# Rework of the FFN norm, the deferred x1 operand sums, the weight-sum DMA schedule, the v-projection start and the output tail of the hybrid conv/attention/FFN block

A Trainium2 kernel in Tile, reviewed for correctness before it was run.

## The reference

~~~python
import jax, jax.numpy as jnp
from jax import lax
import numpy as np
D_MODEL = 1024
BATCH = 1
SEQ = 512
DEPTH = 1
CHUNK = 64
CONV_WIDTH = D_MODEL // 2
CONV_GROUPS = 8
CONV_K = 3
ATTN_HEADS = 8
HEAD_DIM = 64
ATTN_WIDTH = ATTN_HEADS * HEAD_DIM
N_BRANCH = 2
Q_BLOCK = 128
FFN_HIDDEN = 2816
FFN_CONV_K = 3
EPS = 1e-6
IN_SPLITS = (CONV_WIDTH, CONV_WIDTH, CONV_WIDTH, ATTN_WIDTH, ATTN_WIDTH, ATTN_WIDTH, ATTN_HEADS, N_BRANCH * D_MODEL)
IN_WIDTH = sum(IN_SPLITS)
kernel_name = "hybrid_gated_conv_fox_convffn"
def rms_norm(x, g):
    x32 = x.astype(jnp.float32)
    y = x32 * lax.rsqrt(jnp.mean(x32 * x32, axis=-1, keepdims=True) + EPS)
    return y.astype(x.dtype) * g
def causal_dwconv(x, w):
    K = w.shape[0]
    S = x.shape[1]
    xp = jnp.pad(x, ((0, 0), (K - 1, 0), (0, 0)))
    y = xp[:, K - 1:K - 1 + S, :] * w[K - 1]
    for k in range(K - 1):
        y = y + xp[:, k:k + S, :] * w[k]
    return y
def forgetting_attention(q, k, v, log_f):
    B, S, H, hd = q.shape
    scale = 1.0 / np.sqrt(hd).astype(np.float32)
    F = jnp.cumsum(log_f, axis=1).transpose(0, 2, 1)
    qh = q.transpose(0, 2, 1, 3).astype(jnp.float32) * scale
    kh = k.transpose(0, 2, 1, 3).astype(jnp.float32)
    vh = v.transpose(0, 2, 1, 3).astype(jnp.float32)
    nb = S // Q_BLOCK
    q_blocks = qh.reshape(B, H, nb, Q_BLOCK, hd).transpose(2, 0, 1, 3, 4)
    fq_blocks = F.reshape(B, H, nb, Q_BLOCK).transpose(2, 0, 1, 3)
    k_pos = jnp.arange(S)
    def one_block(args):
        q_blk, fq_blk, i = args
        q_pos = i * Q_BLOCK + jnp.arange(Q_BLOCK)
        s = jnp.einsum('bhqd,bhkd->bhqk', q_blk, kh) + fq_blk[..., None] - F[:, :, None, :]
        s = jnp.where(k_pos[None, :] <= q_pos[:, None], s, -jnp.inf)
        p = jax.nn.softmax(s, axis=-1)
        return jnp.einsum('bhqk,bhkd->bhqd', p, vh)
    o = lax.map(one_block, (q_blocks, fq_blocks, jnp.arange(nb)))
    o = o.transpose(1, 0, 3, 2, 4).reshape(B, S, H * hd)
    return o.astype(q.dtype)
def setup_inputs(seed: int = 0) -> dict:
    key = jax.random.key(seed)
    ks = jax.random.split(key, 16)
    f32 = jnp.float32
    L = DEPTH
    x = jax.random.normal(ks[0], (BATCH, SEQ, D_MODEL), f32)
    norm_mix_g = 1.0 + 0.02 * jax.random.normal(ks[1], (L, D_MODEL), f32)
    w_in = jax.random.normal(ks[2], (L, D_MODEL, IN_WIDTH), f32) * D_MODEL ** -0.5
    b_f = 2.0 + 0.5 * jax.random.normal(ks[3], (L, ATTN_HEADS), f32)
    b_gate = 0.02 * jax.random.normal(ks[4], (L, N_BRANCH * D_MODEL), f32)
    conv_mix_w = jax.random.normal(ks[5], (L, CONV_K, CONV_WIDTH), f32) * CONV_K ** -0.5
    w_out_conv = jax.random.normal(ks[6], (L, CONV_WIDTH, D_MODEL), f32) * CONV_WIDTH ** -0.5
    w_out_attn = jax.random.normal(ks[7], (L, ATTN_WIDTH, D_MODEL), f32) * ATTN_WIDTH ** -0.5
    w_o = jax.random.normal(ks[8], (L, D_MODEL, D_MODEL), f32) * D_MODEL ** -0.5
    norm_ffn_g = 1.0 + 0.02 * jax.random.normal(ks[9], (L, D_MODEL), f32)
    w_up = jax.random.normal(ks[10], (L, D_MODEL, 2 * FFN_HIDDEN), f32) * D_MODEL ** -0.5
    conv_ffn_w = jax.random.normal(ks[11], (L, FFN_CONV_K, 2 * FFN_HIDDEN), f32) * FFN_CONV_K ** -0.5
    w_down = jax.random.normal(ks[12], (L, FFN_HIDDEN, D_MODEL), f32) * FFN_HIDDEN ** -0.5
    norm_f_g = 1.0 + 0.02 * jax.random.normal(ks[13], (D_MODEL,), f32)
    return {"x": x, "norm_mix_g": norm_mix_g, "w_in": w_in, "b_f": b_f, "b_gate": b_gate,
            "conv_mix_w": conv_mix_w, "w_out_conv": w_out_conv, "w_out_attn": w_out_attn,
            "w_o": w_o, "norm_ffn_g": norm_ffn_g, "w_up": w_up, "conv_ffn_w": conv_ffn_w,
            "w_down": w_down, "norm_f_g": norm_f_g}
def reference(x, norm_mix_g, w_in, b_f, b_gate, conv_mix_w, w_out_conv, w_out_attn,
              w_o, norm_ffn_g, w_up, conv_ffn_w, w_down, norm_f_g):
    B, S, _ = x.shape
    split_idx = list(np.cumsum(IN_SPLITS)[:-1])
    for l in range(DEPTH):
        h = rms_norm(x, norm_mix_g[l])
        proj = h @ w_in[l]
        cb, cc, cin, q, k, v, f_logit, g_logit = jnp.split(proj, split_idx, axis=-1)
        u = causal_dwconv(cc * cin, conv_mix_w[l])
        y_conv = (cb * u) @ w_out_conv[l]
        log_f = jax.nn.log_sigmoid((f_logit + b_f[l]).astype(jnp.float32))
        o = forgetting_attention(q.reshape(B, S, ATTN_HEADS, HEAD_DIM),
                                 k.reshape(B, S, ATTN_HEADS, HEAD_DIM),
                                 v.reshape(B, S, ATTN_HEADS, HEAD_DIM), log_f)
        y_attn = o @ w_out_attn[l]
        gates = jax.nn.sigmoid(g_logit + b_gate[l])
        g_conv, g_attn = jnp.split(gates, 2, axis=-1)
        x = x + (g_conv * y_conv + g_attn * y_attn) @ w_o[l]
        h = rms_norm(x, norm_ffn_g[l])
        up = causal_dwconv(h @ w_up[l], conv_ffn_w[l])
        a, b = jnp.split(up, 2, axis=-1)
        x = x + (jax.nn.silu(a) * b) @ w_down[l]
    return rms_norm(x, norm_f_g)
_drawn_inputs = setup_inputs
def setup_inputs(seed=0):
    import zlib
    import numpy as np
    out = dict(_drawn_inputs(seed))
    spreads = {}
    factors = {'norm_mix_g': 2.673, 'b_gate': 8.0, 'norm_ffn_g': 11.562, 'norm_f_g': 7.506}
    for name, (base, spread) in spreads.items():
        noise = np.random.default_rng([zlib.crc32(name.encode()), seed]).standard_normal(out[name].shape)
        drawn = base * np.exp(spread * noise) if base else spread * noise
        out[name] = __import__('jax').numpy.asarray(drawn.astype(out[name].dtype))
    for name, factor in factors.items():
        out[name] = (out[name] * factor).astype(out[name].dtype)
    return out
~~~

## The kernel before

This version passed the check below.

Parts that the change does not touch are left out, as marked.

~~~python
from contextlib import ExitStack
import concourse.bass as bass
import concourse.tile as tile
from concourse import mybir
from concourse.masks import make_identity
from concourse._compat import with_exitstack
F32 = mybir.dt.float32
F32R = mybir.dt.float32r
AF = mybir.ActivationFunctionType
ALU = mybir.AluOpType
P = 128
D = 1024
S = 512
KB = D // P
NT = S // P
H = 8
HD = 64
CW = 512
FFN = 2816
NP = FFN // P
EPS = 1e-6
AHEAD = 4
LOOK = 7
NRAW = AHEAD + 1
NWARM = 7
NPP = 4
NCT = 5
BIG = 1e30
PADL, PADR = 16, 120
G1, G2, GF, BG, CM, CF, BF = 0, 8, 16, 24, 40, 52, 184
ME, MO = 185, 186
NV = 187
VW = 4 * HD + H
PADW = {"h": 32, "l": 16}
PHASES = ((0, 12), (12, NP))
NG = 42
NF = 7
STEPS = (
# ... lines 39 to 42 left out
        ((1, 6), (1, 7)), ((1, 8), (1, 9)), ((1, 10),),
    ),
)
HELD = 2
GS = 2
NFF = len(STEPS[0]) + len(STEPS[1])
UPS = (1, 6)
NUP = NFF + 2 * (8 - GS)
PLAIN = [(m, k) for m in (6, 7) for k in range(*PHASES[1])]
PCUTS = (0, 4, 12, 20)
@with_exitstack
def block_kernel(ctx, tc, xT, vecs, wv, win, wmix, wo, wup, wst, wdp, outT):
    nc = tc.nc
    PSUM = bass.MemoryType.PSUM
    cp = ctx.enter_context(tc.tile_pool(name="cp", bufs=1))
    wp = ctx.enter_context(tc.tile_pool(name="wp", bufs=2))
    ps = ctx.enter_context(tc.tile_pool(name="ps", bufs=1, space=PSUM))
    def keep(ins):
        return tc.keep_in_program_order(ins)
    def bank(i, name):
        return ps.tile([P, S], F32, tag=f"b{i}", name=name)
    def ring(*ids):
        st = [0]
        def f(name):
            st[0] += 1
            return bank(ids[(st[0] - 1) % len(ids)], name)
        return f
    vec = cp.tile([P, NV], F32, tag="vec", name="vec")
    def col(i):
        return vec[:, i : i + 1]
    ident = cp.tile([P, P], F32, tag="ident", name="ident")
    make_identity(nc, ident)
    ones = cp.tile([P, P], F32, tag="ones", name="ones")
    nc.vector.memset(ones, 1.0)
    tbl = cp.tile([4 * H, 1], F32, tag="tbl", name="tbl")
    nc.scalar.activation(tbl, ones[: 4 * H, :1], AF.Exp)
    warm = bank(7, "warm")
    for i in range(NWARM):
# ... lines 81 to 87 left out
    dsp = ctx.enter_context(tc.tile_pool(name="dsp", bufs=1, space=bass.MemoryType.DRAM))
    sums = {}
    groups = [[NFF + 2 * j, NFF + 2 * j + 1] for j in range(KB - GS)]
    ngate = len(groups)
    groups += [[NUP + 2 * j, NUP + 2 * j + 1] for j in range(len(UPS))]
    nup = len(groups)
    groups += [list(range(n, min(n + 2, NFF - 1))) for n in range(0, NFF - 1, 2)] + [[NFF - 1]]
    nstep = [len(d) for d in STEPS[0] + STEPS[1]] + [2] * (2 * (KB - GS) + 2 * len(UPS))
    todo = []
    def group(i):
        ns = groups[i]
        t = dsp.tile([P, len(ns), D], F32, tag=f"sum{i}", name=f"sum{i}")
        for k, n in enumerate(ns):
            sums[n] = t[:, k, :]
        w = wst[ns[0] : ns[-1] + 1].rearrange("n p c -> p n c")
        h = nstep[ns[0]]
        w, f = ((lambda a, b, z=z: z[:, :, a * h * P // 2 : b * h * P // 2]) for z in (w, t))
        def copy(dst, src):
            return lambda: keep(nc.sync.dma_start(dst, src))
        def add(dst, src):
            return lambda: keep(nc.gpsimd.dma_start(dst, src, accum_op=ALU.add))
        return [
            copy(f(0, 4), w(6, 10)),
            add(f(0, 4), w(0, 4)),
            copy(f(4, 6), f(0, 2)),
            add(f(4, 6), w(2, 4)),
            copy(f(6, 8), f(4, 6)),
            add(f(6, 8), w(4, 6)),
        ]
    for i0, i1 in ((0, ngate), (ngate, nup), (nup, len(groups))):
        for i in range(i0, i1, 4):
            todo += [op for ops in zip(*(group(x) for x in range(i, min(i + 4, i1)))) for op in ops]
    def tick():
        if todo:
            todo.pop(0)()
    def double(n):
        h = nstep[n]
        return [(f"P{n}", wst[n, :, : 3 * h * P], 3 * h * P), (f"F{n}", sums[n][:, : 4 * h * P], 4 * h * P)]
    def up_n(j):
        return [NUP + 2 * UPS.index(j) + d for d in range(2)]
    def gate_n(j):
        return [NFF + 2 * (j - GS) + d for d in range(2)]
    stream = [(f"v{kb}", wv[kb], S + H) for kb in range(KB)]
    stream += [wi(i) for i in early + late]
    for j in range(KB):
        if 0 < j < GS:
            stream += [wi(20 + j), wi(28 + j)]
        elif j:
            for n in gate_n(j):
                stream += double(n)
        stream.append((f"mix{j}", wmix[j], D))
    stream += [(f"wo{j}", wo[j], D) for j in range(KB)]
    n = 0
    for ph, (j0, j1) in enumerate(PHASES):
        for j in range(j0, j1):
            if j in UPS:
                for m in up_n(j):
                    stream += double(m)
# ... lines 146 to 161 left out
    def load(upto):
        for k in range(len(raws), min(upto, len(stream) - 1) + 1):
# ... lines 164 to 167 left out
            raw = wp.tile([P, D], F32, tag="raw", name=f"raw_{nm}", bufs=NRAW)
# ... lines 169 to 173 left out
            raws.append(raw[:, :ncol])
    def run_later(k, us):
        n = 0
        while n < len(later):
            if later[n][0] <= k and later[n][1] <= us + 0.1:
                us -= later[n][1]
                with after_split():
                    later.pop(n)[3]()
            elif later[n][0] <= k:
                return
            else:
                n += 1
    def flush(banks=None):
        while any(banks is None or set(w[2]) & set(banks) for w in later):
            with after_split():
                later.pop(0)[3]()
    def split(hl=None):
        k = len(parts)
        if k == len(stream):
            return
        nm, _, ncol = stream[k]
        load(k + (LOOK if k >= gs0 else AHEAD))
        if k >= gs0 and (nm[0] in "imwu" or nm[0] == "F" and int(nm[1:]) % 2):
            tick()
        if hl is None:
            hl = []
            for x in "hl":
                if k == 0:
                    wp.tile([P, PADW[x]], F32, tag=f"pad{x}", name=f"pad_{x}")
                hl.append(wp.tile([P, D], F32R, tag=f"w{x}", name=f"w{x}_{nm}", bufs=2)[:, :ncol])
        hi, lo = hl
        raw = raws[k]
        if k < 2:
            for cs in (slice(0, VW), slice(VW, S + H)) if k == 0 else (slice(0, S + H),):
                keep(nc.vector.tensor_copy(hi[:, cs], raw[:, cs]))
        else:
            ins = nc.scalar.activation(hi, raw, AF.Copy)
            order["hi"] = ins.ins
            if k < KB:
                keep(ins)
        ins = nc.vector.tensor_sub(lo, raw, hi.bitcast(F32))
        order["lo"] = ins.ins
        if k < KB:
            keep(ins)
        held[0] -= 1
        parts.append((hi, lo))
        run_later(k, 0.45 if nm[0] in "PF" and int(nm[1:]) >= NUP else {"u": 1.7, "P": 1.6, "F": 0.75, "d": 0}.get(nm[0], 3.5))
    def chunk(name, hl=None):
        k = chunk.n
        chunk.n += 1
        assert stream[k][0] == name
        if len(parts) == k:
            split(hl)
        return parts[k]
    chunk.n = 0
    halves = [slice(0, S // 2), slice(S // 2, S)]
    def mm3(out, wh, wl, xh, xl, start, stop):
        n = out.shape[-1]
        cut = [slice(a, a + 2 * P) for a in range(0, n, 2 * P)] if n > 2 * P else [slice(0, n)]
        trio = ((wh, xh), (wl, xh), (wh, xl))
        for i, (w, x) in enumerate(trio):
            for c, cs in enumerate(cut):
                keep(nc.tensor.matmul(
                    out[:, cs], w, x[:, cs],
                    start=start and i == 0 and c == 0,
                    stop=stop and i == 2 and c == len(cut) - 1,
                ))
    def passes(prods, lead):
        todo = []
        for a, b in ((0, lead), (lead, len(prods))):
# ... lines 244 to 255 left out
    ex = cp.tile([P, NT + 2], F32, tag="ex", name="ex")
# ... lines 257 to 259 left out
    PROD = (
        (1, 0, 2, 0), (2, 1, 0, 0), (6, 2, 0, 1), (0, 6, 1, 0), (3, 3, 1, 1), (5, 4, 2, 1), (4, 5, 3, 0),
    )
    def place_of(f, s_, h=2):
        c = h * (f % 3 if f < 6 else 3) + s_
        return slice(c * P, (c + 1) * P)
# ... lines 266 to 281 left out
    def rstd_col(sums, n, bc, name):
# ... lines 283 to 289 left out
        ms = cp.tile([P, NT], F32, tag="ms", name=f"ms_{name}", bufs=2)
        if n == 2:
            nc.scalar.activation(ms[:, :n], pc[:, :n], AF.Sqrt, bias=eps, scale=1.0 / D)
            rc = cp.tile([P, NT], F32, tag="rc", name=f"rc_{name}", bufs=2)
# ... lines 294 to 296 left out
        rc = cp.tile([P, NT], F32, tag="rc", name=f"rc_{name}", bufs=2)
        nc.gpsimd.tensor_tensor(rc[:, :n], ms[:, :n], ex[:, :n], op=ALU.pow)
        return rc
    def rstd_bc(rc, n, bb, name):
        pb = bank(bb, f"pb_{name}")
        for t in range(n):
# ... lines 303 to 307 left out
    def rstd_sb(pb, name):
        rb = cp.tile([P, S], F32, tag="rb", name=f"rb_{name}")
        nc.scalar.activation(rb, pb, AF.Copy)
        return rb
    xfp = ctx.enter_context(tc.tile_pool(name="xfp", bufs=1))
    xfp.tile([P, PADL], F32, tag="pad", name="pad_xf")
    xf = xfp.tile([P, 4 * KB, 2 * P], F32R, tag="xf", name="xf")
# ... lines 315 to 319 left out
    abp = ab.enter_context(tc.tile_pool(name="abp", bufs=1))
    oth = abp.tile([P, 4, S], F32R, tag="oth", name="oth")
    otl = abp.tile([P, 4, S], F32R, tag="otl", name="otl")
    ych = abp.tile([P, 4, S], F32R, tag="ych", name="ych")
    ycl = abp.tile([P, 4, S], F32R, tag="ycl", name="ycl")
    xqs = {}
    def x_load(q):
        xqs[q] = abp.tile([P, 2, S], F32, tag="xq", name=f"xq{q}", bufs=2)
# ... lines 328 to 338 left out
    ap = at.enter_context(tc.tile_pool(name="ap", bufs=1, side="right"))
    def ct(name):
        return ap.tile([P, S], F32, tag="ct", name=name, bufs=NCT)
    strip = ap.tile([P, S], F32, tag="strip", name="strip")
# ... lines 343 to 352 left out
    vv = ap.tile([P, NT, 4, 2, P], F32R, tag="vv", name="vv")
# ... lines 354 to 358 left out
    def load_x(kb, cs=slice(0, S)):
        if kb == len(xs):
            if kb % 2 == 0:
                load_x.t = ap.tile([P, 2, S], F32, tag="qt" if kb < 4 else "ka", name=f"xs{kb}", bufs=2)
            xs.append(load_x.t[:, kb % 2, :])
        keep(nc.sync.dma_start(xs[kb][:, cs], xT[:, kb, cs]))
    x0 = ap.tile([P, S], F32, tag="pp", name="x0", bufs=NPP)[:, : S // 2 + KB]
# ... lines 366 to 368 left out
    for kb in range(1, AHEAD + 1):
        load_x(kb)
        load(kb)
    def x_of(kb, cs):
        return x0[:, : S // 2] if kb == 0 and cs.start == 0 and cs.stop == S // 2 else xs[kb][:, cs]
    def g1(kb):
        return x0[:, S // 2 + kb : S // 2 + kb + 1]
    def square_x(kb):
# ... lines 377 to 380 left out
        sq = ap.tile([P, S], F32, tag="pp", name=f"sq{kb}", bufs=NPP)
# ... lines 382 to 384 left out
    for kb in range(KB):
        cuts = halves if kb == 0 else [slice(0, S)]
        def x_hi():
            for cs in cuts:
                keep(nc.scalar.activation(xgh[:, kb, cs], x_of(kb, cs), AF.Copy, scale=g1(kb)))
        if kb == 1:
            x_hi()
# ... lines 392 to 394 left out
        elif AHEAD + kb == KB - 1:
            keep(nc.sync.dma_start(vec, vecs[:, :NV]))
        if kb != 1:
            x_hi()
        for cs in cuts:
            keep(nc.vector.scalar_tensor_tensor(
                xgl[:, kb, cs], x_of(kb, cs), g1(kb), xff[:, 2 * kb : 2 * kb + 2].rearrange("p h c -> p (h c)")[:, cs],
                op0=ALU.mult, op1=ALU.subtract,
            ))
        for i in squares[kb]:
            square_x(i)
        def vmm(t, x, w, start, stop, parts=(0, 1)):
            xt = x[:, kb, t * P : (t + 1) * P]
            if 0 in parts:
                keep(nc.tensor.matmul(pa[t][:, :VW], xt, w[:, :VW], start=start, stop=stop))
            if 1 in parts:
                keep(nc.tensor.matmul(
                    pb[t], xt, w[:, VW:], start=start and t % 2 == 0, stop=stop and t % 2 == 1
                ))
        trio = ((xgh, wh), (xgh, wl), (xgl, wh))
        if kb == 0:
            for i, (x, w) in enumerate(trio):
                for t0 in (0, 2):
                    for part in (0, 1):
                        for t in (t0, t0 + 1):
                            vmm(t, x, w, i == 0, False, (part,))
        elif kb < KB - 1:
            for x, w in trio:
                for t in range(NT):
                    vmm(t, x, w, False, False)
        else:
            for t in range(NT):
                for i, (x, w) in enumerate(trio):
                    vmm(t, x, w, False, i == 2)
                if t == 0:
                    rc1 = rstd_col([ssq], NT, 6, "n1")
    def proj(idx, name, evac, bank):
        st = {}
        def half(i):
            if i == 0:
                st["w"] = chunk(f"in{idx}")
                st["p"] = bank(f"p_{name}")
            wh, wl = st["w"]
            for kb in range(4 * i, 4 * i + 4):
                ks = slice(kb * P, (kb + 1) * P)
                mm3(st["p"], wh[:, ks], wl[:, ks], xgh[:, kb, :], xgl[:, kb, :], kb == 0, kb == KB - 1)
            if i == 1:
                while len(parts) < chunk.n + 2:
                    split()
                with after_split():
                    evac(st["p"])
        return [lambda: half(0), lambda: half(1)]
    QB = [ap.tile([P, 2, S], F32R, tag=f"qb{i}", name=f"qb{i}") for i in range(2)]
    KBt = [ap.tile([P, 2, S], F32R, tag=f"kb{i}", name=f"kb{i}") for i in range(2)]
    AUX = (HD, 0)
# ... lines 450 to 454 left out
    QT, KA = {}, {}
    def put_f(dst, f0, eng):
        eng.dma_start(dst.bitcast(F32), fr[f0 : f0 + H + 1 : H, :].bitcast(F32))
    def evac_qk(pr, isq):
        def f(p):
# ... lines 460 to 465 left out
            a = ap.tile([P, 2, S], F32R, tag="qt" if isq else "ka", name=f"a_{nm}", bufs=2)
# ... lines 467 to 510 left out
    PT, PA = {}, {}
    KR = (HD + 4, P)
    def scores(pr, e, qb):
# ... lines 514 to 521 left out
        m = ap.tile([P, 4], F32, tag="m", name=f"m{pr}{e}{qb}", bufs=6)
# ... lines 523 to 525 left out
        pt = ap.tile([P, S], F32, tag="pp", name=f"pp{pr}{e}{qb}", bufs=NPP)
# ... lines 527 to 532 left out
    def transp(pr, e, qb):
        n = (qb + 1) * P
        half, r = qb // 2, qb % 2
        if r == 0:
            PT[pr, e, half] = [
                ap.tile([P, 2 * half + 2, 2 * P], F32R, tag=f"pt{x}{half}", name=f"pt{x}{pr}{e}{half}", bufs=2)
# ... lines 539 to 550 left out
    def attend(pr, half):
# ... lines 552 to 564 left out
        w = ap.tile([P, 2 * P], F32, tag="os", name=f"os{pr}{half}")
# ... lines 566 to 577 left out
    fr = ap.tile([4 * H, S], F32R, tag="fr", name="fr")
    zn = ap.tile([P, S], F32, tag="pp", name="zn", bufs=NPP)[:, : NT * 4 * H]
# ... lines 580 to 585 left out
    z, e, o = (ap.tile([n, S], F32, tag="pp", name=nm, bufs=NPP) for nm in ("fz", "fe", "fo"))
# ... lines 587 to 595 left out
    def forget_rows():
        hi = ap.tile([n, S], F32R, tag="ct", name="fh", bufs=NCT)
# ... lines 598 to 628 left out
    with after_split():
        forget()
    run_all(proj(16, "k0", st.append, ring(6)))
    with after_split():
        forget_rows()
        evac_qk(0, True)(st[0])
        evac_qk(0, False)(st[1])
    run_all(proj(13, "q1", evac_qk(1, True), ring(0)))
    run_all(proj(17, "k1", evac_qk(1, False), ring(1)))
    acc, bank_s, bank_t = ring(2, 0, 1), ring(3, 4), ring(5, 6)
    fill = []
    gp = []
    for idx in late:
        kind, i = divmod(idx, 4)
        if idx >= 20:
            ev = gp.append
        else:
            ev = (evac_cb(i), evac_cc(i), evac_cin(i), evac_qk(i, True), evac_qk(i, False))[kind]
        fill += proj(idx, f"in{idx}", ev, acc)
    units = [(pr, e, qb) for pr in range(4) for hf in range(2) for qb in (2 * hf, 2 * hf + 1) for e in range(2)]
    LT, LA = 3, 5
    n = len(units)
    for i in range(n + LA):
        if i < n:
            scores(*units[i])
            tick()
            if i % 2:
                tick()
        if i in (2, 6):
            x_load(i // 6)
        take = 1 if i < n + LA - 1 else len(fill)
        for _ in range(min(take, len(fill))):
            fill.pop(0)()
        if 0 <= i - LT < n:
            transp(*units[i - LT])
# ... lines 664 to 673 left out
    gxp = gx.enter_context(tc.tile_pool(name="gxp", bufs=1, side="right"))
    txh = gxp.tile([P, KB // 2, 4, 2 * P], F32R, tag="txh", name="txh")
    txl = gxp.tile([P, KB // 2, 4, 2 * P], F32R, tag="txl", name="txl")
    gxp.tile([P, PADR], F32, tag="pad", name="pad_gx")
    mg = ExitStack()
    mp = mg.enter_context(tc.tile_pool(name="mp", bufs=1))
    mh = mp.tile([P, KB, S], F32R, tag="mh", name="mh")
    ml = mp.tile([P, KB, S], F32R, tag="ml", name="ml")
    def mt(name):
        return mp.tile([P, S], F32, tag="mt", name=name, bufs=9)
# ... lines 684 to 726 left out
    for j in range(KB):
# ... lines 728 to 758 left out
        nc.vector.tensor_add(a, a, b)
        nc.scalar.activation(mh[:, j, :], a, AF.Copy)
        nc.vector.tensor_sub(ml[:, j, :], a, mh.bitcast(F32)[:, j, :])
    gx.close()
    xp = ctx.enter_context(tc.tile_pool(name="xp", bufs=1, side="right"))
    x1d = dsp.tile([P, KB, S], F32, tag="x1d", name="x1d")
    x1h = xp.tile([P, KB, S], F32R, tag="x1h", name="x1h")
    x1l = xp.tile([P, KB * S + PADR], F32R, tag="x1l", name="x1l")[:, : KB * S]
    x1l = x1l.rearrange("p (a b) -> p a b", b=S)
    ssq2 = xp.tile([P, S], F32, tag="ssq", name="ssq2")
    def square_into(ssq, x, first, pool, name):
        if first:
            nc.scalar.activation(ssq, x, AF.Square)
        else:
            sq = pool.tile([P, S], F32, tag="sq", name=name)
            nc.scalar.activation(sq, x, AF.Square)
            nc.gpsimd.tensor_add(ssq, ssq, sq)
    def lead(names, xh, xl, mid=None, late=None):
        w = [chunk(n) for n in names]
        p = [acc(f"p_{n}") for n in names]
        def part(i, kbs):
            for kb in kbs:
                ks = slice(kb * P, (kb + 1) * P)
                mm3(p[i], w[i][0][:, ks], w[i][1][:, ks], xh[:, kb, :], xl[:, kb, :], kb == 0, kb == KB - 1)
        part(0, range(KB - 1))
        if mid is not None:
            mid()
        part(1, range(4))
        part(0, (KB - 1,))
        part(1, range(4, KB))
        if late is not None:
            late()
        return p
    def block(name, xh, xl, lead=False):
        wh, wl = chunk(name)
        q = acc(f"p_{name}")
        for kb in range(KB):
            ks = slice(kb * P, (kb + 1) * P)
            if lead and kb < 2:
                if kb:
                    passes([
                        (q[:, cs], 0, wh[:, b], wl[:, b], xh[:, a, cs], xl[:, a, cs], True, False)
                        for a, b in enumerate((slice(0, P), ks)) for cs in halves
                    ], 4)
                continue
            mm3(q, wh[:, ks], wl[:, ks], xh[:, kb, :], xl[:, kb, :], kb == 0, kb == KB - 1)
        return q
    po, xr = None, []
    for j in range(KB):
        if j == 0:
            po = lead(["wo0", "wo1"], mh, ml)
        p = po[j] if j < 2 else block(f"wo{j}", mh, ml)
        for i in range(len(xr), min(j + 3, KB)):
            xr.append(mt(f"xr{i}"))
            nc.gpsimd.dma_start(xr[i], xT[:, i, :])
        y = xr[j]
        nc.vector.tensor_add(y, p, y)
        nc.scalar.activation(x1h[:, j, :], y, AF.Copy, scale=col(G2 + j))
        nc.vector.scalar_tensor_tensor(
            x1l[:, j, :], y, col(G2 + j), x1h.bitcast(F32)[:, j, :], op0=ALU.mult, op1=ALU.subtract,
        )
        square_into(ssq2, y, j == 0, mp, f"sq2_{j}")
        nc.gpsimd.dma_start(x1d[:, j, :], y)
        q, i = divmod(j, 2)
        if i == 0:
            xs2 = mp.tile([P, 4, 2 * P], F32, tag="xs2", name=f"xs2{q}", bufs=2)
        nc.scalar.activation(xs2[:, 2 * i : 2 * i + 2].rearrange("p h c -> p (h c)"), y, AF.Copy, scale=col(G2 + j))
        if i:
            t1, t3, t4, t2 = b11, b12, b21, b22 = [xs2[:, a] for a in range(4)]
            nc.vector.tensor_sub(t1, b11, b12)
            nc.vector.tensor_sub(t3, b22, b12)
            nc.vector.scalar_tensor_tensor(t2, t1, -1.0, b22, op0=ALU.mult, op1=ALU.subtract)
            nc.vector.scalar_tensor_tensor(t4, t2, -1.0, b21, op0=ALU.mult, op1=ALU.subtract)
            qs = slice(4 * q, 4 * q + 4)
            nc.scalar.activation(tfh[:, qs], xs2, AF.Copy)
            nc.vector.tensor_sub(tfl[:, qs], xs2, xff[:, qs])
    mg.close()
    ab.close()
    fp = ctx.enter_context(tc.tile_pool(name="fp", bufs=1))
    gh = fp.tile([P, NG, 2 * P], F32R, tag="gh", name="gh")
    gl = fp.tile([P, NG, 2 * P], F32R, tag="gl", name="gl")
    halves_of = "p (h c) -> p h c"
    acc = ring(4, 5, 6, 7, 0, 1, 2, 3)
    ssq3 = xp.tile([P, S], F32, tag="ssq", name="ssq3")
    def place(ph, q):
        return (q - PHASES[ph][0] // 2) * (NF + ph)
    def fz(name):
        fz.n += 2
        a = 2 * KB + fz.n % (2 * KB)
        return xg[:, a : a + 2].rearrange("p h c -> p (h c)")
    fz.n = 0
    xg = x1 = None
    def x1_form(q, g):
        if g < 3:
            m, h = ((0, 0), (1, 0), (1, 1))[g]
            return x1h[:, 2 * q + m, halves[h]], x1l[:, 2 * q + m, halves[h]]
        i = 4 * q + (0, 3, 1, 2)[g - 3]
        return tfh[:, i], tfl[:, i]
    def up_pair(j):
        nonlocal xg, x1
        p23, p45, p16, p7 = banks = [acc(f"us{j}{i}") for i in range(4)]
        pair(up_n(j), x1_form, banks)
        z = fp.tile([P, S], F32, tag="fu", name=f"uz{j}", bufs=3)
        u = fp.tile([P, S], F32, tag="fu", name=f"uu{j}", bufs=3)[:, : S // 2]
        lo, hi = halves
        with after_split():
            nc.scalar.activation(z[:, lo], p16[:, lo], AF.Copy)
            nc.vector.tensor_add(z[:, hi], p16[:, hi], z[:, lo])
            nc.vector.tensor_add(u, p7[:, lo], z[:, hi])
            nc.vector.tensor_add(z[:, hi], p45[:, hi], z[:, hi])
            nc.vector.tensor_add(p23, p23, z)
            p45h = p45.rearrange(halves_of, h=2)
            nc.vector.tensor_add(p45h, p45h, u.unsqueeze(1).to_broadcast([P, 2, S // 2]))
        if j == UPS[-1]:
            xg = xfp.tile([P, 4 * KB, 2 * P], F32, tag="xf", name="xg")
            x1 = xg[:, : 2 * KB].rearrange(whole, h=2)
            for a in range(0, KB, 4):
                nc.gpsimd.dma_start(x1[:, a : a + 4, :], x1d[:, a : a + 4, :])
        return p23, p45
    def up(j, rb2, pu=None):
        uu = []
        if j in UPS:
            pu = up_pair(j)
        for s_ in range(2):
            p = pu[s_] if pu else block(f"up{2 * j + s_}", x1h, x1l, True)
            z = p if j < PHASES[1][0] else fz(f"fz{j}{s_}")
            if s_ and j in UPS:
                nc.vector.scalar_tensor_tensor(z, p, -1.0, rb2, op0=ALU.mult, op1=ALU.mult)
            else:
                nc.vector.tensor_mul(z, p, rb2)
            u = fp.tile([P, S], F32, tag="fu", name=f"fu{j}{s_}", bufs=3)
            taps(u, z, CF + 3 * (2 * j + s_))
            uu.append(u)
        return uu
    def glu(ph, j, uu):
        a, b = uu
        q, k = j // 2, len(parts) - 1
        g0 = place(ph, q)
        nc.scalar.activation(a, a, AF.Silu)
        if j % 2 == 0:
            ge = glu.even = fp.tile([P, 2, 2 * P], F32, tag="ge", name=f"ge{q}", bufs=2)
            keep(nc.gpsimd.tensor_mul(ge, a.rearrange(halves_of, h=2), b.rearrange(halves_of, h=2)))
            return
        flush()
        ge = glu.even
        go = fp.tile([P, 6, 2 * P], F32, tag="gr", name=f"go{q}")
        def mul(eng):
            return eng.tensor_mul(go[:, 0:2, :], a.rearrange(halves_of, h=2), b.rearrange(halves_of, h=2))
        if j + 1 < PHASES[ph][1]:
            keep(mul(nc.gpsimd))
        else:
            later.append((k + 3, 0.7, (("q", q),), lambda: mul(nc.vector)))
        b11, b12 = ge[:, 0, :], ge[:, 1, :]
        b21, b22, t1, t2, t3, t4 = (go[:, i, :] for i in range(6))
        def t13():
            nc.vector.tensor_sub(t1, b11, b12)
            nc.vector.tensor_sub(t3, b22, b12)
        def t24():
            nc.vector.scalar_tensor_tensor(t2, t1, -1.0, b22, op0=ALU.mult, op1=ALU.subtract)
            nc.vector.scalar_tensor_tensor(t4, t2, -1.0, b21, op0=ALU.mult, op1=ALU.subtract)
        def hl(src, gs):
            def f():
                nc.scalar.activation(gh[:, gs, :], src, AF.Copy)
# ... lines 922 to 932 left out
    def combine(ph, i, banks, ids):
# ... lines 934 to 942 left out
        def u3():
            t["u"] = fz(f"cu{ph}{i}")[:, : 2 * P]
            nc.vector.tensor_add(t["u"], p7, t["z"][:, th[1]])
            nc.vector.tensor_add(m1[:, th[1]], p45[:, th[1]], m1[:, th[1]])
# ... lines 947 to 950 left out
        def a4():
            m2h = m2.rearrange(halves_of, h=2)
            nc.vector.tensor_sub(m2h, m2h, t["u"].unsqueeze(1).to_broadcast([P, 2, 2 * P]))
        for f, us, x in ((z1, 0.42, 2), (a1, 0.7, 0), (u3, 0.85, 3), (a2, 0.7, 1), (a3, 0.7, None), (a4, 0.7, None)):
            later.append((0, us, () if x is None else ids if x == 3 else (ids[x],), f))
        if ph == 1:
            for m in (2 * i, 2 * i + 1):
                later.append((0, 0.8, (), lambda m=m: final_square(m)))
    def final_square(m):
        y = x1[:, m, :]
        if final_square.first:
            final_square.first = False
            nc.scalar.activation(ssq3, y, AF.Square)
        else:
            sq = fp.tile([P, S], F32, tag="fu", name=f"sq3_{m}", bufs=3)
            nc.scalar.activation(sq, y, AF.Square)
            nc.vector.tensor_add(ssq3, ssq3, sq)
        nc.scalar.activation(y, y, AF.Copy, scale=col(GF + m))
    final_square.first = True
    X, Y = (6, 7, 0, 1), (2, 3, 4, 5)
    open_ = {}
    def down(ph, n0):
        sets = ({0: X, 1: Y, 3: X, 2: Y}, {0: X, 2: Y, 1: Y})[ph]
        todo, wants = [], {}
        for n, d in enumerate(STEPS[ph]):
            for kind in "PF":
                prods = []
                for s_, (i, q) in enumerate(d):
                    for f, g, b, h in PROD:
                        if (f < 3) == (kind == "P"):
                            wants.setdefault(f"{kind}{n0 + n}", []).append(("q", q))
                            prods.append((place_of(f, s_, len(d)), i, place(ph, q) + g, b, h))
                todo.append((f"{kind}{n0 + n}", prods))
        users = [{(i, b) for _, i, _, b, _ in prods} for _, prods in todo]
        for n, (name, prods) in enumerate(todo):
            wh, wl = chunk(name)
            flush(wants[name])
            before = set().union(*users[:n])
            after = set().union(*users[n + 1 :])
            out = []
            for cs, i, g, b, h in prods:
                if i not in open_:
                    flush(sets[i])
                    open_[i] = [bank(x, f"dn{ph}{i}{x}") for x in sets[i]]
                out.append((
                    open_[i][b][:, th[h]], (i, b), wh[:, cs], wl[:, cs], gh[:, g, :], gl[:, g, :],
                    (i, b) not in before and (ph, i) != (1, HELD), (i, b) not in after and (ph, i) != (0, HELD),
                ))
            passes(out, len(out))
            if name[0] == "F":
                for i in sorted({i for _, i, *_ in prods}):
                    if (i, 0) not in after and (ph, i) != (0, HELD):
                        combine(ph, i, open_.pop(i), sets[i])
            split_next()
            if ph and n == 6:
                with after_split():
                    nc.scalar.activation(ex[:, NT + 1 :], eps, AF.Sqrt)
    for ph, (j0, j1) in enumerate(PHASES):
        if ph:
            flush()
            acc = ring(*X)
        for j in range(j0, j1):
            pu = None
            if j == 0:
                nrm = {}
                def mid():
                    nrm["c"] = rstd_col([ssq2], NT, 6, "n2")
                def late():
                    nrm["b"] = rstd_sb(rstd_bc(nrm["c"], NT, 7, "n2"), "n2")
                pu = lead(["up0", "up1"], x1h, x1l, mid, late)
            glu(ph, j, up(j, nrm["b"], pu))
        down(ph, ph * len(STEPS[0]))
    where = {}
    def fetch(c, hl=None):
        a, b = PCUTS[c], PCUTS[c + 1]
        w = chunk(f"dp{c}", hl)
        for n, mk in enumerate(PLAIN[a:b]):
            where[mk] = [x[:, n * P : (n + 1) * P] for x in w]
    SLOT = ((0, NF), (1, 2))
    kall = range(*PHASES[1])
    def plain(m, t, ks, p, opens, closes):
        for k in ks:
            while (m, k) not in where:
                fetch(plain.c)
                plain.c += 1
            wh, wl = where[m, k]
            g = place(1, k // 2) + SLOT[k % 2][t]
            mm3(p, wh, wl, gh[:, g, :], gl[:, g, :], opens and k == kall[0], closes and k == kall[-1])
    plain.c = 0
    m6 = KB - 2
    wx = fp.tile([P, 6, 2 * P], F32R, tag="gr", name="wx").rearrange("p a b -> p (a b)")
    fetch(0, [wx[:, a : a + 4 * P] for a in (80, 752)])
    fetch(1)
    fetch(2)
    flush()
    pdA, pdB6, pdB7 = bank(6, "pdA"), bank(7, "pdB6"), bank(0, "pdB7")
    pd = ((pdA[:, th[0]], pdA[:, th[1]]), (pdB6[:, th[0]], pdB7[:, th[0]]))
    idr = gh[:, 40, :P]
    nc.scalar.activation(idr, ident, AF.Copy)
    xlast = (gh[:, 41, :], gl[:, 41, :])
    y7 = x1[:, KB - 1, halves[1]]
    nc.scalar.activation(xlast[0], y7, AF.Copy)
    nc.vector.tensor_sub(xlast[1], y7, xlast[0].bitcast(F32))
    def plain7(m, t, ks):
        if m + t == 2 and ks[0] == kall[0]:
            for i, x in enumerate(xlast):
                keep(nc.tensor.matmul(pd[t][m], idr, x, start=i == 0, stop=False))
        plain(m6 + m, t, ks, pd[t][m], m == 0 or (t == 1 and m == 0), m == 1 or t == 1)
    def fin_sum(t, m):
        y = x1[:, m6 + m, halves[t]]
        r = y
        if m + t == 2:
            r = pd[t][m]
        else:
            nc.vector.tensor_add(y, pd[t][m], y)
        sq = fp.tile([P, S], F32, tag="fu", name=f"sq3_{m}{t}", bufs=3)[:, : S // 2]
        nc.scalar.activation(sq, r, AF.Square)
        nc.scalar.activation(y, r, AF.Copy, scale=col(GF + m6 + m))
        return sq
    def fin_col(t, sqs):
        s_ = ssq3[:, halves[t]]
        nc.vector.tensor_add(s_, s_, sqs[0])
        return rstd_col([s_, sqs[1]], 2, 2 + t, f"n3{t}")
    def fin_out(t, rc):
        hs = halves[t]
        pb = rstd_bc(rc, 2, (1, 4)[t], f"n3{t}")[:, : S // 2]
        rs = fp.tile([P, S], F32, tag="fu", name=f"rs{t}", bufs=3)[:, : S // 2]
        parts_ = ((0, 1), (1, 3), (3, 5), (5, 6), (6, 8))
        for a, b in parts_[:4]:
            y = x1[:, a:b, hs]
            keep(nc.vector.tensor_mul(y, y, pb.unsqueeze(1).to_broadcast([P, b - a, S // 2])))
        keep(nc.scalar.activation(rs, pb, AF.Copy))
        y = x1[:, 6:8, hs]
        keep(nc.gpsimd.tensor_mul(y, y, rs.unsqueeze(1).to_broadcast([P, 2, S // 2])))
        for g in (0, 1, 2, 3, 4):
            a, b = parts_[g]
            keep((nc.sync, nc.scalar)[t * (g in (1, 2))].dma_start(outT[:, a:b, hs], x1[:, a:b, hs]))
    def warm_on(n):
        for i in range(n):
            keep(nc.tensor.matmul(warm_to, gh[:, i, :P], gl[:, i, :], start=True, stop=True))
    warm_to = bank(5, "warm_to")[:, : 2 * P]
    for m in range(2):
        plain7(m, 0, kall)
    sqA = [fin_sum(0, 0), fin_sum(0, 1)]
    plain7(0, 1, kall)
    sqB = [fin_sum(1, 0)]
    plain7(1, 1, kall[:3])
    rcA = fin_col(0, sqA)
    plain7(1, 1, kall[3:6])
    fin_out(0, rcA)
    plain7(1, 1, kall[6:])
    sqB.append(fin_sum(1, 1))
    warm_on(3)
    rcB = fin_col(1, sqB)
    warm_on(6)
    fin_out(1, rcB)
_INS = ["xT", "vecs", "wv", "win", "wmix", "wo", "wup", "wst", "wdp"]
_OUTS = [((P, KB, S), "float32")]
def _layout(i):
# ... lines 1110 to 1122 left out
    vecs[:, G1 : G1 + 8] = cols(i["norm_mix_g"][0])
    vecs[:, G2 : G2 + 8] = cols(i["norm_ffn_g"][0])
    vecs[:, GF : GF + 8] = cols(i["norm_f_g"])
    vecs[:, BG : BG + 16] = cols(i["b_gate"][0])
    vecs[:, NV : NV + S // 2] = x.T[:P, : S // 2]
# ... lines 1128 to 1179 left out
def kernel(**inputs):
# ... lines 1181 to 1188 left out
    for name in _INS:
        a = _np.ascontiguousarray(laid[name])
        arrays[f"in_{name}_dram"] = a
        args.append(nc.dram_tensor(f"in_{name}_dram", a.shape, _mybir.dt.from_np(a.dtype), kind="ExternalInput").ap())
    for i, (shape, dtype) in enumerate(_OUTS):
        dt = _mybir.dt.from_np(_np.dtype(dtype))
        args.append(nc.dram_tensor(f"out_{i}_dram", shape, dt, kind="ExternalOutput").ap())
# ... lines 1196 to 1201 left out
~~~

## The change

The change takes work off the critical path between phases. The second norm's scale is formed directly as a broadcast row: an F32R hi/lo ones-matmul, then Sqrt and reciprocal. The Strassen sums of x1 are queued through `later`, with the last pair rebuilt from `x1d`. The paired up-projections move to j = 2 and 7, the weight-sum DMAs are spread more thinly over attention, and `fz` scratch is used from j = 8. In the tail, the gamma scalings are deferred and the output is written in four even groups per half.

~~~diff
--- before.py
+++ after.py
@@ -45,9 +45,9 @@
 )
 HELD = 2
 GS = 2
 NFF = len(STEPS[0]) + len(STEPS[1])
-UPS = (1, 6)
+UPS = (2, 7)
 NUP = NFF + 2 * (8 - GS)
 PLAIN = [(m, k) for m in (6, 7) for k in range(*PHASES[1])]
 PCUTS = (0, 4, 12, 20)
 @with_exitstack
@@ -113,9 +113,9 @@
             add(f(4, 6), w(2, 4)),
             copy(f(6, 8), f(4, 6)),
             add(f(6, 8), w(4, 6)),
         ]
-    for i0, i1 in ((0, ngate), (ngate, nup), (nup, len(groups))):
+    for i0, i1 in ((0, ngate), (ngate, len(groups))):
         for i in range(i0, i1, 4):
             todo += [op for ops in zip(*(group(x) for x in range(i, min(i + 4, i1)))) for op in ops]
     def tick():
         if todo:
@@ -203,10 +203,13 @@
                 hl.append(wp.tile([P, D], F32R, tag=f"w{x}", name=f"w{x}_{nm}", bufs=2)[:, :ncol])
         hi, lo = hl
         raw = raws[k]
         if k < 2:
-            for cs in (slice(0, VW), slice(VW, S + H)) if k == 0 else (slice(0, S + H),):
-                keep(nc.vector.tensor_copy(hi[:, cs], raw[:, cs]))
+            if k:
+                keep(nc.scalar.activation(hi[:, :VW], raw[:, :VW], AF.Copy))
+            else:
+                keep(nc.vector.tensor_copy(hi[:, :VW], raw[:, :VW]))
+            keep(nc.vector.tensor_copy(hi[:, VW:], raw[:, VW:]))
         else:
             ins = nc.scalar.activation(hi, raw, AF.Copy)
             order["hi"] = ins.ins
             if k < KB:
@@ -411,14 +414,14 @@
                 keep(nc.tensor.matmul(
                     pb[t], xt, w[:, VW:], start=start and t % 2 == 0, stop=stop and t % 2 == 1
                 ))
         trio = ((xgh, wh), (xgh, wl), (xgl, wh))
-        if kb == 0:
+        if kb < 2:
             for i, (x, w) in enumerate(trio):
-                for t0 in (0, 2):
+                for ts in ((0, 1), (2, 3)) if kb == 0 else (range(NT),):
                     for part in (0, 1):
-                        for t in (t0, t0 + 1):
-                            vmm(t, x, w, i == 0, False, (part,))
+                        for t in ts:
+                            vmm(t, x, w, kb + i == 0, False, (part,))
         elif kb < KB - 1:
             for x, w in trio:
                 for t in range(NT):
                     vmm(t, x, w, False, False)
@@ -651,10 +654,8 @@
     for i in range(n + LA):
         if i < n:
             scores(*units[i])
             tick()
-            if i % 2:
-                tick()
         if i in (2, 6):
             x_load(i // 6)
         take = 1 if i < n + LA - 1 else len(fill)
         for _ in range(min(take, len(fill))):
@@ -780,11 +781,12 @@
             for kb in kbs:
                 ks = slice(kb * P, (kb + 1) * P)
                 mm3(p[i], w[i][0][:, ks], w[i][1][:, ks], xh[:, kb, :], xl[:, kb, :], kb == 0, kb == KB - 1)
         part(0, range(KB - 1))
+        part(1, range(2))
         if mid is not None:
             mid()
-        part(1, range(4))
+        part(1, range(2, 4))
         part(0, (KB - 1,))
         part(1, range(4, KB))
         if late is not None:
             late()
@@ -802,8 +804,23 @@
                     ], 4)
                 continue
             mm3(q, wh[:, ks], wl[:, ks], xh[:, kb, :], xl[:, kb, :], kb == 0, kb == KB - 1)
         return q
+    def x1_sums(q, x):
+        t1, t3, t4, t2 = b11, b12, b21, b22 = [x[:, a] for a in range(4)]
+        qs = slice(4 * q, 4 * q + 4)
+        def t13():
+            nc.vector.tensor_sub(t1, b11, b12)
+            nc.vector.tensor_sub(t3, b22, b12)
+        def t24():
+            nc.vector.scalar_tensor_tensor(t2, t1, -1.0, b22, op0=ALU.mult, op1=ALU.subtract)
+            nc.vector.scalar_tensor_tensor(t4, t2, -1.0, b21, op0=ALU.mult, op1=ALU.subtract)
+        def hl():
+            nc.scalar.activation(tfh[:, qs], x, AF.Copy)
+            nc.vector.tensor_sub(tfl[:, qs], x, xff[:, qs])
+        k = len(parts) - 1
+        for n, us, f in ((1, 0.85, t13), (1, 0.85, t24), (2, 1.25, hl)):
+            later.append((k + n, us, (("xf", q),), f))
     po, xr = None, []
     for j in range(KB):
         if j == 0:
             po = lead(["wo0", "wo1"], mh, ml)
@@ -819,20 +836,15 @@
         )
         square_into(ssq2, y, j == 0, mp, f"sq2_{j}")
         nc.gpsimd.dma_start(x1d[:, j, :], y)
         q, i = divmod(j, 2)
-        if i == 0:
-            xs2 = mp.tile([P, 4, 2 * P], F32, tag="xs2", name=f"xs2{q}", bufs=2)
-        nc.scalar.activation(xs2[:, 2 * i : 2 * i + 2].rearrange("p h c -> p (h c)"), y, AF.Copy, scale=col(G2 + j))
-        if i:
-            t1, t3, t4, t2 = b11, b12, b21, b22 = [xs2[:, a] for a in range(4)]
-            nc.vector.tensor_sub(t1, b11, b12)
-            nc.vector.tensor_sub(t3, b22, b12)
-            nc.vector.scalar_tensor_tensor(t2, t1, -1.0, b22, op0=ALU.mult, op1=ALU.subtract)
-            nc.vector.scalar_tensor_tensor(t4, t2, -1.0, b21, op0=ALU.mult, op1=ALU.subtract)
-            qs = slice(4 * q, 4 * q + 4)
-            nc.scalar.activation(tfh[:, qs], xs2, AF.Copy)
-            nc.vector.tensor_sub(tfl[:, qs], xs2, xff[:, qs])
+        if q < 3:
+            if i == 0:
+                xs2 = mp.tile([P, 4, 2 * P], F32, tag="xs2", name=f"xs2{q}", bufs=2)
+            nc.scalar.activation(xs2[:, 2 * i : 2 * i + 2].rearrange("p h c -> p (h c)"), y, AF.Copy, scale=col(G2 + j))
+            if i:
+                x1_sums(q, xs2)
+    flush()
     mg.close()
     ab.close()
     fp = ctx.enter_context(tc.tile_pool(name="fp", bufs=1))
     gh = fp.tile([P, NG, 2 * P], F32R, tag="gh", name="gh")
@@ -855,8 +867,9 @@
         i = 4 * q + (0, 3, 1, 2)[g - 3]
         return tfh[:, i], tfl[:, i]
     def up_pair(j):
         nonlocal xg, x1
+        flush([("xf", q) for q in range(4)])
         p23, p45, p16, p7 = banks = [acc(f"us{j}{i}") for i in range(4)]
         pair(up_n(j), x1_form, banks)
         z = fp.tile([P, S], F32, tag="fu", name=f"uz{j}", bufs=3)
         u = fp.tile([P, S], F32, tag="fu", name=f"uu{j}", bufs=3)[:, : S // 2]
@@ -880,9 +893,9 @@
         if j in UPS:
             pu = up_pair(j)
         for s_ in range(2):
             p = pu[s_] if pu else block(f"up{2 * j + s_}", x1h, x1l, True)
-            z = p if j < PHASES[1][0] else fz(f"fz{j}{s_}")
+            z = p if j <= UPS[-1] else fz(f"fz{j}{s_}")
             if s_ and j in UPS:
                 nc.vector.scalar_tensor_tensor(z, p, -1.0, rb2, op0=ALU.mult, op1=ALU.mult)
             else:
                 nc.vector.tensor_mul(z, p, rb2)
@@ -964,10 +977,13 @@
         else:
             sq = fp.tile([P, S], F32, tag="fu", name=f"sq3_{m}", bufs=3)
             nc.scalar.activation(sq, y, AF.Square)
             nc.vector.tensor_add(ssq3, ssq3, sq)
-        nc.scalar.activation(y, y, AF.Copy, scale=col(GF + m))
-    final_square.first = True
+        scales.append(lambda: nc.scalar.activation(y, y, AF.Copy, scale=col(GF + m)))
+        if not final_square.last:
+            scales.pop()()
+    scales = []
+    final_square.first, final_square.last = True, False
     X, Y = (6, 7, 0, 1), (2, 3, 4, 5)
     open_ = {}
     def down(ph, n0):
         sets = ({0: X, 1: Y, 3: X, 2: Y}, {0: X, 2: Y, 1: Y})[ph]
@@ -1004,8 +1020,14 @@
             split_next()
             if ph and n == 6:
                 with after_split():
                     nc.scalar.activation(ex[:, NT + 1 :], eps, AF.Sqrt)
+    x3 = fp.tile([P, 6, 2 * P], F32, tag="gr", name="x3")[:, :4, :]
+    for i in range(2):
+        y = x3[:, 2 * i : 2 * i + 2].rearrange("p h c -> p (h c)")
+        nc.gpsimd.dma_start(y, x1d[:, KB - 2 + i, :])
+        nc.scalar.activation(y, y, AF.Copy, scale=col(G2 + KB - 2 + i))
+    x1_sums(3, x3)
     for ph, (j0, j1) in enumerate(PHASES):
         if ph:
             flush()
             acc = ring(*X)
@@ -1013,12 +1035,24 @@
             pu = None
             if j == 0:
                 nrm = {}
                 def mid():
-                    nrm["c"] = rstd_col([ssq2], NT, 6, "n2")
-                def late():
-                    nrm["b"] = rstd_sb(rstd_bc(nrm["c"], NT, 7, "n2"), "n2")
-                pu = lead(["up0", "up1"], x1h, x1l, mid, late)
+                    pc = bank(6, "pc_n2")
+                    one = gh[:, 2, :P]
+                    nc.scalar.activation(one, ones, AF.Copy)
+                    s2 = [x[:, :2].rearrange("p h c -> p (h c)") for x in (gh, gl)]
+                    nc.scalar.activation(s2[0], ssq2, AF.Copy)
+                    nc.vector.tensor_sub(s2[1], ssq2, s2[0].bitcast(F32))
+                    for i, x in enumerate(s2):
+                        for c, cs in enumerate(halves):
+                            keep(nc.tensor.matmul(
+                                pc[:, cs], one, x[:, cs], start=i + c == 0, stop=i + c == 2
+                            ))
+                    rb2 = cp.tile([P, S], F32, tag="rb", name="rb_n2")
+                    nc.scalar.activation(rb2, pc, AF.Sqrt, bias=eps, scale=1.0 / D)
+                    nc.vector.reciprocal(rb2, rb2)
+                    nrm["b"] = rb2
+                pu = lead(["up0", "up1"], x1h, x1l, mid)
             glu(ph, j, up(j, nrm["b"], pu))
         down(ph, ph * len(STEPS[0]))
     where = {}
     def fetch(c, hl=None):
@@ -1041,8 +1075,9 @@
     wx = fp.tile([P, 6, 2 * P], F32R, tag="gr", name="wx").rearrange("p a b -> p (a b)")
     fetch(0, [wx[:, a : a + 4 * P] for a in (80, 752)])
     fetch(1)
     fetch(2)
+    final_square.last = True
     flush()
     pdA, pdB6, pdB7 = bank(6, "pdA"), bank(7, "pdB6"), bank(0, "pdB7")
     pd = ((pdA[:, th[0]], pdA[:, th[1]]), (pdB6[:, th[0]], pdB7[:, th[0]]))
     idr = gh[:, 40, :P]
@@ -1064,42 +1099,44 @@
         else:
             nc.vector.tensor_add(y, pd[t][m], y)
         sq = fp.tile([P, S], F32, tag="fu", name=f"sq3_{m}{t}", bufs=3)[:, : S // 2]
         nc.scalar.activation(sq, r, AF.Square)
-        nc.scalar.activation(y, r, AF.Copy, scale=col(GF + m6 + m))
+        if t:
+            nc.scalar.activation(y, r, AF.Copy, scale=col(GF + m6 + m))
+        else:
+            scales.insert(m, lambda: nc.scalar.activation(y, y, AF.Copy, scale=col(GF + m6 + m)))
         return sq
     def fin_col(t, sqs):
         s_ = ssq3[:, halves[t]]
-        nc.vector.tensor_add(s_, s_, sqs[0])
-        return rstd_col([s_, sqs[1]], 2, 2 + t, f"n3{t}")
+        for sq in sqs[: 2 - t]:
+            nc.vector.tensor_add(s_, s_, sq)
+        return rstd_col([s_, *sqs[2 - t :]], 2, 2 + t, f"n3{t}")
     def fin_out(t, rc):
         hs = halves[t]
         pb = rstd_bc(rc, 2, (1, 4)[t], f"n3{t}")[:, : S // 2]
-        rs = fp.tile([P, S], F32, tag="fu", name=f"rs{t}", bufs=3)[:, : S // 2]
-        parts_ = ((0, 1), (1, 3), (3, 5), (5, 6), (6, 8))
-        for a, b in parts_[:4]:
-            y = x1[:, a:b, hs]
-            keep(nc.vector.tensor_mul(y, y, pb.unsqueeze(1).to_broadcast([P, b - a, S // 2])))
-        keep(nc.scalar.activation(rs, pb, AF.Copy))
-        y = x1[:, 6:8, hs]
-        keep(nc.gpsimd.tensor_mul(y, y, rs.unsqueeze(1).to_broadcast([P, 2, S // 2])))
-        for g in (0, 1, 2, 3, 4):
-            a, b = parts_[g]
-            keep((nc.sync, nc.scalar)[t * (g in (1, 2))].dma_start(outT[:, a:b, hs], x1[:, a:b, hs]))
+        for g in range(4):
+            y = x1[:, 2 * g : 2 * g + 2, hs]
+            keep(nc.vector.tensor_mul(y, y, pb.unsqueeze(1).to_broadcast([P, 2, S // 2])))
+        for g in range(4):
+            keep((nc.sync, nc.scalar)[t * (g % 2)].dma_start(
+                outT[:, 2 * g : 2 * g + 2, hs], x1[:, 2 * g : 2 * g + 2, hs]
+            ))
     def warm_on(n):
         for i in range(n):
             keep(nc.tensor.matmul(warm_to, gh[:, i, :P], gl[:, i, :], start=True, stop=True))
     warm_to = bank(5, "warm_to")[:, : 2 * P]
     for m in range(2):
         plain7(m, 0, kall)
     sqA = [fin_sum(0, 0), fin_sum(0, 1)]
+    for f in scales:
+        f()
     plain7(0, 1, kall)
+    plain7(1, 1, kall[:2])
+    rcA = fin_col(0, sqA)
     sqB = [fin_sum(1, 0)]
-    plain7(1, 1, kall[:3])
-    rcA = fin_col(0, sqA)
-    plain7(1, 1, kall[3:6])
+    plain7(1, 1, kall[2:5])
     fin_out(0, rcA)
-    plain7(1, 1, kall[6:])
+    plain7(1, 1, kall[5:])
     sqB.append(fin_sum(1, 1))
     warm_on(3)
     rcB = fin_col(1, sqB)
     warm_on(6)
~~~

## The check

The check is the build for the chip, then a run in the instruction-level simulator with its race detector on. The run must end, and the outputs must be finite and agree with the reference within bounds. The ways it can end:

A. it passes
B. a data race: two accesses to the same memory (SBUF, PSUM or DRAM) that nothing orders, a PSUM bank conflict among them
C. a semaphore race: a wait that different increments can meet, or an increment or clear that is not ordered with a wait and can change what the wait sees
D. deadlock or hang: instructions wait on each other for ever, whether the build finds the cycle, the simulator stops, or the run times out
E. NaN or inf turns up in an output or on the way
F. wrong values: finite, but they differ from the reference by more than the check allows
G. a read of memory that was never written or still holds another tile's data, or an access out of bounds
H. the build refuses the kernel: no space, an operand or instruction that the hardware rules do not allow, or a check of the builder such as low-precision accumulation
I. the chip stops the program with an error

## The review, before the run

**Weight-sum ticks (least trusted).** `sums[n]` is filled only by ops popped from `todo`, and nothing shown makes an `F{n}` load wait for ops not yet emitted.
- With NFF = 20 (12 + 8 steps, inferred because `STEPS` is mostly hidden) there are 19 groups and 114 ops.
- Attention now gives 32 ticks, down from 48. The gate groups need 36 ops, and j = 2 needs 21 of them, so the gates are safe.
- UPS j = 2 is group 6, whose last add is op 36+20+1 = 57. If `gs0` is at `mix0`, splits through `up0` bring the count to 57. A four-ahead load emitted at `up1` then just fits; a literal `LOOK` of 7 would see only 54.
- On the same assumption, F4 needs 81 against 79, and F19 needs 114 against about 106.
- If `gs0` lies before the `late` projections, up to 18 more ticks arrive and every bound holds. The `"i"` in `"imwu"` allows that reading.
- `gs0`, `load` and the gate loop are hidden, so this stays open. A shortfall would give stale sums, or an unwritten `sum18`.

**x1 sums.**
- `xs2` has two slots. The q = 0 closures run at the `wo2` and `wo3` splits (0.85+0.85, then 1.25, against 3.5), before q = 2 first writes at j = 4.
- `flush()` precedes `mg.close()`, so no closure outlives `mp`.
- `x3` takes the single `gr` slot. The odd `glu` calls `flush()` before `go0`, and `up_pair` flushes the `("xf", q)` entries before its matmuls.
- The `x1d` store and the `x3` reload are tracked through the DRAM tile.
- `run_later` cannot reorder t13, t24 and hl, because it returns at the first due entry that does not fit.

**New `mid()`.**
- `pc` is bank 6; `up0` and `up1` hold banks 4 and 5. The ring reaches bank 6 again only at `up2`.
- `start=i + c == 0` fires once. The Trainium skill's PSUM page says it clears the written bits of the whole 2 KiB bank, so the second half's first matmul overwrites and the lo pass accumulates. `mm3` uses the same form.
- `gh[:, :2]`, `gl[:, :2]` and `gh[:, 2, :P]` do not overlap each other, and are overwritten by `glu` only after tracked reads.
- `rb` has one slot, and the n1 readers come earlier. `eps` is already used as a Sqrt bias.
- hi plus lo keeps the sum accurate. The skill's ScalarE page measures Sqrt within tens of ULP, which is harmless here.

**v start.** `hi[:, :VW]` and `hi[:, VW:]` cover all 520 columns. `kb + i == 0` starts only at kb = 0. For kb = 1, `range(NT)` with both parts covers the same matmuls as before.

**lead.** Chunk 1 is cut 0–1, 2–3, 4–7, so each kb runs once. The two open groups sit in different banks.

**UPS and fz.** `xg` is allocated after the j = 7 pair, and `fz` is used only from j = 8, so it is never None. The eight-place ring has its hazards tracked by region. The acc ring advances by the same total. `_layout` must follow `UPS`; it is hidden, but the stream already does.

**Tail.**
- Each lambda closes over its own call's `y` and `m`.
- `scales` is drained after `sqA` and before `fin_out(0)`, so every half is scaled before its multiply. For t = 1, rows 6 and 7 scale immediately.
- `fin_col(0)` adds both squares and passes one sum; `fin_col(1)` adds one and passes two.
- `kall[:2]`, `[2:5]` and `[5:]` cover all ten k, with one start and one stop.
- Banks 0 to 7 are used without a clash. Four groups of two rows cover all eight output rows. `fu` demand falls.

**Order and space.** No new pool tag is added. Kept orders follow program order, and the new data dependencies all point backward. The raw slot waits are as before.

The tick count is the one suspicion that visible code does not close. The rest traces clean, and regrouping the op batches while moving UPS later looks like a consistent retuning.

A 0.66, B 0.03, C 0.01, D 0.04, E 0.03, F 0.09, G 0.11, H 0.02, I 0.01

Forecast: A

## The result

The version produced NaN or inf.

~~~text
NonfiniteError: sum18_102 has 65536 nan elements, 100%
~~~

## The repair

A later version passed the same check. Against the failing version:

~~~diff
--- before.py
+++ after.py
@@ -189,18 +189,20 @@
                 later.pop(0)[3]()
     def split(hl=None):
         k = len(parts)
         if k == len(stream):
             return
         nm, _, ncol = stream[k]
         load(k + (LOOK if k >= gs0 else AHEAD))
         if k >= gs0 and (nm[0] in "imwu" or nm[0] == "F" and int(nm[1:]) % 2):
             tick()
+            if nm[0] in "mw":
+                tick()
         if hl is None:
             hl = []
             for x in "hl":
                 if k == 0:
                     wp.tile([P, PADW[x]], F32, tag=f"pad{x}", name=f"pad_{x}")
                 hl.append(wp.tile([P, D], F32R, tag=f"w{x}", name=f"w{x}_{nm}", bufs=2)[:, :ncol])
         hi, lo = hl
         raw = raws[k]
         if k < 2:
~~~

## Why

**Fault.** The load of `F19` was emitted before any instruction that writes `sum18`. `todo` holds the DMA ops that build the weight sums, and each `tick()` emits one of them. No printed line makes a load wait for the ops of its own group. Tile sees a read with no earlier write, so it has nothing to order, and the simulator finds its NaN fill.

**The message names the reader.**
- `STEPS` is partly left out, but the steps can be counted. Phase 0 has 6 values of q times 4 accumulators, which is 24 products and 12 steps. Phase 1 has 5 times 3, which is 15 products and 8 steps. So `NFF` is 20.
- There are 6 gate groups, 2 UPS groups and 11 down groups, 19 in all. `sum18` is the last one, `[19]`.
- Its step is the visible `((1, 10),)`, so h = 1. `sums[n][:, : 4 * h * P]` is then 512 columns by 128 partitions, or 65536 elements, the number in the message.
- The first op of `sum18`, `copy(f(0, 4), w(6, 10))`, fills half of those columns. A NaN share of 100% means that not even this op came before the load.

**Position of the ops.** After the change the groups run 0–3, 4–5, 6–9, 10–13, 14–17, 18, with six ops each. `sum18` owns ops 109 to 114. In the old grouping it shared ops 97 to 114 with `sum16` and `sum17`, and its first op was number 99.

**Ticks before the load of `F19`,** counting from `mix0`:
- attention gives 32;
- `mix` gives 8, `in21` and `in29` give 2, `wo` gives 8;
- the odd gate sums give 6, the odd UPS sums 2;
- `up` gives 40 (20 values of j, two each);
- `F1` to `F15` give 8.

The total is 106 for any look-ahead from 4 to 7. That is below 109, hence the fully unwritten read. The old version had 16 more from `if i % 2:` followed by `tick()`, so 122 against 114. The margin was 8 and the change removed 16.

The removed ticks are the decisive edit. Under the old grouping, 106 ticks would still have missed op 111, the copy into the last quarter of `sum18` (counted, not run). The new grouping made the read wholly unwritten.

**A second effect, counted but not run.** By the same tally with a look-ahead of 4, `F4` is loaded at 79 ticks while its group's last add is op 81. `F4` to `F18` would then read sums that are finite but lack their last add. Had the NaN not come up, those would have been wrong values.

**Repair.** The whole repair is `if nm[0] in "mw":` with its `tick()` in `split`. The 8 `mix` and 8 `wo` splits give exactly 16 more ticks, all before the FFN stream. The count at `F19` returns to 122, so all 114 ops come before it, and Tile can order each load behind its writes. `F4` rises to 95. This cures the fault rather than silencing the check, but the budget is still implicit: nothing printed asserts it. The regrouping, `UPS = (2, 7)`, the new `mid()`, the `x1_sums` queue and the new tail all stay as they were, so none of them needed a change to pass.

**Not settled.** The value of `gs0`, the body of `load` and the steady look-ahead are left out. The run shows only that fewer than 109 ops had been emitted. A true look-ahead of 7 would have left part of `sum14` unwritten at `F12`, and the tool did not report that, which suggests a shorter effective distance.

## On a chip

Yes, it would do harm: the `F19` weights would be whatever bytes that DRAM tile held, and the down-projection blocks built from accumulator 1 would be wrong, with nothing shown that would raise an error. This rests on the code alone; it was not run on a chip.

## The review in hindsight

The review found the cause and the right number: "F19 needs 114 against about 106", with "an unwritten `sum18`" as the consequence. It then forecast A.

The step that went wrong is "If `gs0` lies before the `late` projections, up to 18 more ticks arrive and every bound holds. The `"i"` in `"imwu"` allows that reading." The letter is no evidence for that. `stream += [wi(20 + j), wi(28 + j)]` puts `in21` and `in29` after `mix0`, so the `"i"` is needed even when `gs0` is at `mix0`. The value of `gs0` is left out, so the code alone could not close the question. The review said that it stays open, yet its forecast leaned on the favourable reading.

Two visible counts should have raised the weight of failure. On the review's own assumption the old version had 122 ticks against 114 ops, and deleting `if i % 2:` with its `tick()` takes 16. And the new grouping puts all of `sum18` at ops 109 to 114, so 106 means no write at all, which is NaN rather than a stale sum. E was given 0.03, and G, the read of unwritten memory, 0.11.

Nothing in the runs contradicts the findings for the other areas: the repair left that code unchanged and the check passed.

## What to carry to other kernels

Where writes are emitted from a queue, one per call at scattered places, count the calls before each read and compare them with the queue position of the last write that the read needs. When a change thins those calls or regroups the queue, recount every consumer to the last one, and compare the calls removed with the old margin. Tile's own tracking puts a read behind the writes already emitted and a later write behind that read, so a late producer shows up as unwritten or half-built data rather than as a race.
